# A change to a kernel

A Trainium2 kernel in raw Bass. Each change is traced through the code before it is run; then its result is given, and at the end why.

## The inputs

From the reference program:

~~~python
D_MODEL = 1024
BATCH = 1
SEQ = 512
DEPTH = 1
DEC_BATCH = 8
DEC_SEQ = 16
PAST_LEN = 512
CHUNK = 64
Q_BLOCK = 128
HEAD_DIM = 64
A_HEADS = 8
A_KV_HEADS = 2
A_REP = A_HEADS // A_KV_HEADS
IDX_HEADS = 4
IDX_DIM = 64
TOPK_MAX = 256
B_HEADS = 8
N_BRANCH = 2
ROPE_THETA = 10000.0
N_EXPERTS = 16
N_GROUPS = 4
EXP_PER_GROUP = N_EXPERTS // N_GROUPS
TOP_K = 2
D_EXPERT = 512
RMS_EPS = 1e-6
A_WIDTH = A_HEADS * HEAD_DIM
B_WIDTH = B_HEADS * HEAD_DIM
IN_SIZES = (A_WIDTH, A_KV_HEADS * HEAD_DIM, A_KV_HEADS * HEAD_DIM, IDX_HEADS * IDX_DIM, IDX_DIM,
            IDX_HEADS, B_WIDTH, B_WIDTH, B_WIDTH, N_BRANCH * D_MODEL)
N_IN = sum(IN_SIZES)
kernel_name = "hybrid_dsa_stickbreak_moe_stream_step"
_drawn_inputs = setup_inputs
def setup_inputs(seed: int = 0) -> dict:
    key = jax.random.key(seed)
    ks = jax.random.split(key, 24)
    def nrm(k, shape, scale):
        return jax.random.normal(k, shape, jnp.float32) * scale
    return {
        "x_prompt": nrm(ks[0], (BATCH, SEQ, D_MODEL), 1.0),
        "x_sample": nrm(ks[1], (DEC_BATCH, DEC_SEQ, D_MODEL), 1.0),
        "cache_a_k": nrm(ks[2], (DEPTH, DEC_BATCH, PAST_LEN, A_KV_HEADS, HEAD_DIM), 1.0),
        "cache_a_v": nrm(ks[3], (DEPTH, DEC_BATCH, PAST_LEN, A_KV_HEADS, HEAD_DIM), 1.0),
        "cache_idx_k": nrm(ks[4], (DEPTH, DEC_BATCH, PAST_LEN, IDX_DIM), 1.0),
        "cache_b_k": nrm(ks[5], (DEPTH, DEC_BATCH, PAST_LEN, B_HEADS, HEAD_DIM), 1.0),
        "cache_b_v": nrm(ks[6], (DEPTH, DEC_BATCH, PAST_LEN, B_HEADS, HEAD_DIM), 1.0),
        "c_prompt": nrm(ks[7], (BATCH, D_MODEL), 1.0),
        "c_sample": nrm(ks[8], (DEC_BATCH, D_MODEL), 1.0),
        "norm1_g": 1.0 + nrm(ks[9], (DEPTH, D_MODEL), 0.02),
        "norm2_g": 1.0 + nrm(ks[10], (DEPTH, D_MODEL), 0.02),
        "w_ada": nrm(ks[11], (DEPTH, D_MODEL, 6 * D_MODEL), 0.5 * D_MODEL ** -0.5),
        "b_ada": nrm(ks[12], (DEPTH, 6 * D_MODEL), 0.01),
        "w_in": nrm(ks[13], (DEPTH, D_MODEL, N_IN), D_MODEL ** -0.5),
        "qn_g": 1.0 + nrm(ks[14], (DEPTH, HEAD_DIM), 0.02),
        "kn_g": 1.0 + nrm(ks[15], (DEPTH, HEAD_DIM), 0.02),
        "w_branch_a": nrm(ks[16], (DEPTH, A_WIDTH, D_MODEL), A_WIDTH ** -0.5),
        "w_branch_b": nrm(ks[17], (DEPTH, B_WIDTH, D_MODEL), B_WIDTH ** -0.5),
        "w_out": nrm(ks[18], (DEPTH, D_MODEL, D_MODEL), D_MODEL ** -0.5),
        "w_router": nrm(ks[19], (D_MODEL, N_EXPERTS), D_MODEL ** -0.5),
        "b_router": nrm(ks[20], (N_EXPERTS,), 0.01),
        "w_exp_gate": nrm(ks[21], (DEPTH, N_EXPERTS, D_MODEL, D_EXPERT), D_MODEL ** -0.5),
        "w_exp_up": nrm(ks[22], (DEPTH, N_EXPERTS, D_MODEL, D_EXPERT), D_MODEL ** -0.5),
        "w_exp_down": nrm(ks[23], (DEPTH, N_EXPERTS, D_EXPERT, D_MODEL), D_EXPERT ** -0.5),
    }
def setup_inputs(seed=0):
    import zlib
    import numpy as np
    out = dict(_drawn_inputs(seed))
    spreads = {}
    factors = {'norm1_g': 2.948, 'qn_g': 8.0, 'kn_g': 3.014}
    for name, (base, spread) in spreads.items():
        noise = np.random.default_rng([zlib.crc32(name.encode()), seed]).standard_normal(out[name].shape)
        drawn = base * np.exp(spread * noise) if base else spread * noise
        out[name] = __import__('jax').numpy.asarray(drawn.astype(out[name].dtype))
    for name, factor in factors.items():
        out[name] = (out[name] * factor).astype(out[name].dtype)
    return out
~~~

## The kernel

This version passes the check below. Parts that the changes do not touch are left out, as marked.

~~~python
from contextlib import ExitStack
import numpy as np
import concourse.bass as bass
from concourse import mybir
F32 = mybir.dt.float32
BF16 = mybir.dt.bfloat16
I32 = mybir.dt.int32
U32 = mybir.dt.uint32
ALU = mybir.AluOpType
ACT = mybir.ActivationFunctionType
X = mybir.AxisListType.X
P = 128
D = 1024
KD = D // P
SEQ = 512
DEC_B, DEC_S, PAST = 8, 16, 512
NT = SEQ // P + DEC_B * DEC_S // P
TOK = NT * P
SMP = NT - 1
HD = 64
# ... lines 21 to 24 left out
NE, NG, EPG = 16, 4, 4
# ... lines 26 to 29 left out
EPS = 1e-6
# ... lines 31 to 34 left out
BIG = 1e30
OUT_OF_REACH = -3.0e38
# ... lines 37 to 44 stand in the diff
NSLAB = 4
O_F = NSLAB * SLAB
O_QB = O_F + 5120
O_KB = O_QB + 2560
O_VB = O_KB + 2560
O_VA = O_VB + 2560
O_OA = O_VA + 640
# ... lines 52 to 58 stand in the diff
O_ST = O_MB + 960
O_TMP = O_ST + 180
N_TMP = 9830
MEM = O_TMP + N_TMP
def host_constants():
    i = np.arange(P)
    ident = np.eye(P, dtype=np.float32)
    neg_tri = -(i[:, None] >= i[None, :]).astype(np.float32)
    neg_ones = -np.ones((P, P), np.float32)
    own = (i[:, None] // DEC_S) == (i[None, :] // DEC_S)
    own_batch = np.where(own, 0.0, OUT_OF_REACH).astype(np.float32)
    cf = np.zeros((P, NCF), np.float32)
# ... lines 71 to 86 stand in the diff
    cb[:, 256:384] = np.where((i[None, :] // CHUNK) <= (i[:, None] // CHUNK), 0.0, -BIG)
    cb[:, 384:512] = (i[:, None] < i[None, :])
# ... lines 89 to 104 left out
def build(nc, a, o, scratch):
    ctx = ExitStack()
    with ctx:
        def sem(name):
            return ctx.enter_context(nc.semaphore(name))
        mem = ctx.enter_context(nc.sbuf_tensor("mem", [P, MEM], F32))
        ps = ctx.enter_context(nc.psum_tensor("ps", [P, 8 * 512], F32))
        def view(at, n, pat=None, **dims):
            v = mem[:, at:at + n]
            return v if pat is None else v.rearrange(pat, **dims)
        def bview(at, n, pat=None, **dims):
# ... lines 116 to 123 left out
        slab_no = {s: n for n, s in enumerate(slabs)}
# ... lines 125 to 140 left out
        ident = view(O_CF, 128)
        neg_tri = view(O_CF + 128, 128)
        neg_ones = view(O_CF + 256, 128)
# ... lines 144 to 155 stand in the diff
        before_b = bview(O_CB + 192, 128)
        ones_b = bview(O_CB + 256, 128)
# ... lines 158 to 162 left out
        st = O_ST
# ... lines 164 to 212 left out
        sg = [[view(O_TMP + 7168 + 640 * i + 320 * j, 320) for j in range(2)] for i in range(2)]
        gb = [[view(O_TMP + 8448 + 640 * i + 320 * j, 320) for j in range(2)] for i in range(2)]
# ... lines 215 to 226 stand in the diff
            R4[name] = view(rt + 20 * n, 20, "p (t g) -> p t g", t=NT)
        rt += 160
# ... lines 229 to 237 left out
        den = view(rt + 40, 5); rden = view(rt + 45, 5)
        ew = [view(rt + 50 + 5 * i, 5) for i in range(2)]
# ... lines 240 to 268 stand in the diff
            return ps[:, 512 * i:512 * i + n]
        xp = a["x_prompt"].rearrange("b s d -> (b s) d")
# ... lines 271 to 276 stand in the diff
        rows2["y"] = (o[0].rearrange("b s d -> (b s) d"), o[1].rearrange("b s d -> (b s) d"))
        def out_rows(name, t):
# ... lines 279 to 282 left out
        def slab_moves(s, n):
# ... lines 284 to 302 left out
            if s[0] in ("ak", "av"):
                v = f.rearrange("p (b c n) -> p b c n", b=DEC_B, c=4)
                src = a["cache_a_k" if s[0] == "ak" else "cache_a_v"][0].rearrange("b (c p) h d -> b p c (h d)", p=P)
# ... lines 306 to 419 left out
        def result(eng, key):
            eng.wait_ge(full[place[key][0]], nfull[key])
            return bank(place[key][0])
# ... lines 423 to 432 left out
        m9_st, kb_st, h2_st = ((m9_st0, m9_st1), (kb_st0, kb_st1),
                                      (h2_st0, h2_st1))
        ro_st = (ro_st0, ro_st1)
        act_did, dve_did, pool_did = sem("act_did"), sem("dve_did"), sem("pool_did")
        (s9_ready, s9T_ready, m9_raw, m9_ready, h_sums, h_ready, sq_ready, ss10_ready,
         rms10_ready, ro_ready, qibd_ready, relu_used, kbt_ready, vb_ready, mask_ready) = (
            sem(n) for n in "s9_ready s9T_ready m9_raw m9_ready h_sums h_ready sq_ready ss10_ready "
                            "rms10_ready ro_ready qibd_ready relu_used "
                            " kbt_ready vb_ready mask_ready".split())
        (qabd_ready, nmax_ready, exp_ready, prob_ready, pT_act, pT_dve, av_done) = (
            sem(n) for n in " qabd_ready nmax_ready exp_ready prob_ready pT_act pT_dve av_done".split())
        (qbbd_ready, z_full, l_ready, sp_ready, cum_full, att_ready, kcT_act, kcT_dve, bv_done, ob_ready, ob_full,
         zq_full, zq_ready) = (
            sem(n) for n in "qbbd_ready z_full l_ready sp_ready cum_full att_ready kcT_act kcT_dve bv_done ob_ready "
                            "ob_full zq_full zq_ready".split())
        (sg_ready, gb_ready, merged, merge_read, x1_ready, sum2_ready, h2_ready, h2T_ready, e_in, e_out,
         sel_ready, jobs_ready, slots_ready, wo_done) = (
# ... lines 450 to 462 stand in the diff
        class Own:
            def __init__(self, eng, s):
# ... lines 465 to 468 left out
            def settle(self):
                self.eng.wait_ge(self.s, self.n)
        def bcast(v, shape, axis):
            return v.unsqueeze(axis).broadcast_to(shape)
# ... lines 473 to 487 left out
        def _(sp):
# ... lines 489 to 491 left out
            for j in range(4):
                q = slice(32 * j, 32 * j + 32)
                for dst, src, n in ((b9, a["b_ada"], 12), (g9[:, 0:2, :], a["norm1_g"], 2), (g9[:, 2:4, :], a["norm2_g"], 2)):
                    row = src.rearrange("a (i j n) -> a j i n", i=n, j=4)[:, j]
                    sp.dma_start(dst[q], row.broadcast_to([32, n, P])).then_inc(bg_ld, 16)
            for n, s in enumerate(slabs):
                if n >= NSLAB:
                    sp.wait_ge(slab_used, n - NSLAB + 1)
                for dst, src in slab_moves(s, n):
                    sp.dma_start(dst, src).then_inc(slab_ld[n % NSLAB], 16)
                if n == NSLAB - 1:
                    sp.dma_start(xt[:, 0:SMP, :], xp.rearrange("(t p) n -> p t n", p=P)).then_inc(x_ld, 16)
                    sp.dma_start(xt[:, SMP, :], xs).then_inc(x_ld, 16)
                    ada_rows(sp, 0, 4, m9_first_st)
                    sp.wait_ge(m9_first_st, 64)
                    spread(sp, bc1, 0, 2048, bc1_ld, bc1_prompt_ld)
                if n == NSLAB:
                    sp.dma_start(view(O_CB, NCB // 2), a["const_b"]).then_inc(cb_ld, 16)
                if s == ("brb",):
                    sp.wait_ge(bv_done, NB)
# ... lines 512 to 539 stand in the diff
            for t in range(NT):
                sp.wait_ge(e_out, 100 + t + 1)
                sp.dma_start(out_rows("y", t), yc[t]).then_inc(out_st, 16)
            sp.wait_ge(out_st, 16 * NT)
        @block.gpsimd
        def _(pool):
# ... lines 546 to 548 left out
            for i, n in enumerate(("qn_g", "kn_g")):
                lo, hi = (0, AH) if i == 0 else (AH, AH + AKV)
                for h in range(lo, hi):
                    pool.dma_start(gains[:, h, :], a[n].broadcast_to([P, HD])).then_inc(rot_ld, 16)
# ... lines 553 to 590 left out
            for i in range(16):
                m, h = i // 2, i % 2
                pool.wait_ge(gb_ready, i + 1)
                g.tensor_tensor(mergedT[:, m, 320 * h:320 * h + 320], gb[i % 2][0], gb[i % 2][1],
                                ALU.add).then_inc(merged, 1)
# ... lines 596 to 633 stand in the diff
            pool.wait_ge(ro_st[1], 64)
# ... lines 635 to 637 left out
        def _(act):
# ... lines 639 to 827 left out
            for t in range(NT + 2):
                if t < NT:
# ... lines 830 to 832 left out
                    s.activation(rstd2[:, t:t + 1], ssum2[:, t:t + 1], ACT.Sqrt, scale=1.0 / D, bias=eps).then_inc(sum2_ready, 1)
                if t >= 2:
# ... lines 835 to 837 left out
                    for h in range(2):
# ... lines 839 to 841 left out
                        act.sem_inc(free[place[("h2T", u, h)][0]], 1)
# ... lines 843 to 878 stand in the diff
        @block.vector
        def _(dve):
            own = Own(dve, dve_did)
            v = nc.vector
            def step(ins):
                own(ins)
                own.settle()
# ... lines 886 to 910 left out
            for t in range(NT):
                x_ = tok[:, t, 0:960].rearrange("p (h d) -> p h d", d=HD)
# ... lines 913 to 934 left out
            for h in range(IH):
                for par in range(2):
                    src = featT[HD * (h % 2):HD * (h % 2) + HD, 5 + h // 2, SEQ:TOK].rearrange(
# ... lines 938 to 986 left out
            for r_ in range(REP):
                for g in range(AKV):
                    dst = qa_bd[HD * g:HD * g + HD, :, HD * g + DEC_S * r_:HD * g + DEC_S * r_ + DEC_S]
                    src = featT[HD * g:HD * g + HD, r_, SEQ:TOK].rearrange("p (b q) -> p b q", b=DEC_B)
# ... lines 991 to 1110 left out
                    dve.sem_inc(free[place[("wo", t, n)][0]], 1)
# ... lines 1112 to 1127 left out
                read(("lg", t), v.tensor_copy(R3["lg"][:, t, :], r[:, 0:NE]))
# ... lines 1129 to 1136 left out
            lg, aff, bi, ing, bm, oh1, oh2, pr, sb, t1, t2 = (R3[k] for k in "lg aff bi ing bm oh1 oh2 pr sb t1 t2".split())
# ... lines 1138 to 1141 left out
            dve.sem_inc(e_in, 1)
            dve.wait_ge(e_out, 100)
# ... lines 1144 to 1150 stand in the diff
            own(v.tensor_tensor(R4["q"], b4[:, :, :, 0], b4[:, :, :, 1], ALU.min))
            own(v.tensor_tensor(R4["r"], b4[:, :, :, 2], b4[:, :, :, 3], ALU.max))
# ... lines 1153 to 1179 left out
            own(v.tensor_tensor(sel_b, oh1, oh2, ALU.add))
            own.settle()
# ... lines 1182 to 1191 stand in the diff
                own(v.tensor_copy(dst[:, 0:d], src[:, 0:d]))
                own(v.tensor_tensor(dst[:, d:NE], src[:, d:NE], src[:, 0:NE - d], ALU.add))
# ... lines 1194 to 1231 stand in the diff
                step(v.tensor_reduce(aw[i], t2, X, ALU.add))
            step(v.tensor_tensor(den, aw[0], aw[1], ALU.add))
# ... lines 1234 to 1278 stand in the diff
                step(v.scalar_tensor_tensor(c, y2[t][:, 1, :], ew[1][:, t:t + 1], y2[t][:, 0, :], ALU.mult, ALU.add))
                step(v.tensor_tensor(c, c, g2[t == SMP], ALU.mult))
                v.tensor_tensor(c, c, x1[:, t, :], ALU.add).then_inc(e_out, 1)
        @block.tensor
        def _(pe):
            mm, tr = nc.tensor.matmul, nc.tensor.transpose
            def slab_wait(s):
                n = slab_no[s]
                pe.wait_ge(slab_ld[n % NSLAB], landed[n])
# ... lines 1288 to 1292 left out
            def turn4(dst, blocks):
                for k, b in enumerate(blocks):
                    last = tr(dst[:, P * k:P * k + P], b, ident)
                return last
# ... lines 1297 to 1406 left out
            def scores(i):
# ... lines 1408 to 1410 left out
                if i < BH:
                    hs = slice(HD * (i % 2), HD * (i % 2) + HD)
                    for c in (0, 1, 3, 2):
                        at, w = zcol[c], SEQ - P * c
# ... lines 1415 to 1427 left out
            def cumulate(i):
                z, e = zreg(i), (ebuf_p if i < BH else ebuf_s)[i % 2]
                pe.wait_ge(sp_ready, i + 1)
                if i < BH:
                    for c in range(4):
                        at, w = zcol[c], SEQ - P * c
                        last = mm(z[:, at:at + w], neg_tri, e[:, at:at + w], start=False, stop=True, skip_group_check=True)
                        for c2 in range(c + 1, 4):
                            w2 = SEQ - P * c2
                            last = mm(z[:, at + w - w2:at + w], neg_ones, e[:, zcol[c2]:zcol[c2] + w2], start=False, stop=True,
                                      skip_group_check=True)
# ... lines 1439 to 1522 left out
            def values(u):
# ... lines 1524 to 1534 left out
                else:
                    for c in range(NC_KEYS + 1):
                        w = cav[:, un[1], c, :] if c < NC_KEYS else va[:, SMP, :]
                        last = mm(b[:, 0:P], w, probT[u % 2][:, c, :], start=(c == 0), stop=(c == NC_KEYS),
                                  skip_group_check=True)
# ... lines 1540 to 1560 left out
            def pair_scores(i):
# ... lines 1562 to 1566 left out
                for lo, w in ((0, PAST), (PAST, P)):
                    for j in range(NPAIR):
                        keys = kbT[:, j, SEQ:TOK] if lo else kcT[i % 2][:, j, :]
                        last = mm(zreg(i)[32 * j:32 * j + 32, lo:lo + w], qb_bd[:, b_, j, :], keys, start=True, stop=True,
                                  skip_group_check=True)
# ... lines 1572 to 1630 left out
            for t in range(NT + 3):
# ... lines 1632 to 1639 left out
                if t == NT - 1:
                    result(pe, ("wo", NT - 1, 1))
# ... lines 1642 to 1648 stand in the diff
            mm(b[:, 0:NT * NE], before_b, sel_b, start=True, stop=False, skip_group_check=True)
            for t in range(NT - 1):
# ... lines 1651 to 1657 left out
            filled("cnt", last)
# ... lines 1659 to 1718 stand in the diff
def _out_shapes():
# ... lines 1720 to 1724 left out
def kernel(**inputs):
# ... lines 1726 to 1731 left out
    for name, arr in given.items():
        arrays[f"in_{name}"] = arr
        a[name] = nc.dram_tensor(f"in_{name}", arr.shape, mybir.dt.from_np(arr.dtype), kind="ExternalInput").ap()
# ... lines 1735 to 1741 stand in the diff
~~~

## The check

Each version is built for the chip and then run in the instruction-level simulator with its race detector on. The run must end, and the outputs must be finite and agree with the reference within bounds. A version can fail by a data race, a semaphore race, a deadlock, NaN or inf, wrong values, a read of memory that it has not written, or a refusal by the build. The simulator fills memory that was never written with NaN and refuses most reads of bytes that still belong to an earlier tile.

## Change 1, to the kernel above

~~~diff
--- before.py
+++ after.py
@@ -37,8 +37,9 @@
 TAKEN = -3.39e38
 TAKEN_BELOW = -3.2e38
 COL = dict(qa=0, kvq=512, kiwi=1024, qb=1092, kb=1604, vb=2116, gl=2628)
-JOBS = 26
-PAIRS = JOBS // 2
+UNIT = 64
+UNITS = NE + 2 * TOK // UNIT
+HALF = D // 2
 NCOND = 1 + DEC_B
 EXP_LN_SET = 6
 SLAB = 4096
@@ -52,7 +53,7 @@
 O_OB = O_OA + 2560
 O_H = O_OB + 2560
 O_CF = O_H + 5120
-NCF = 5 * 128 + 16 + 16 + 3 * JOBS + 4 * NT + 2
+NCF = 5 * 128 + 16 + 16 + 3 * UNITS + 4 * NT + 3
 O_CB = O_CF + NCF
 NCB = 5 * 128 + 2 * 8 * 128
 O_MB = O_CB + NCB // 2
@@ -71,16 +72,17 @@
     cf[:, 0:512] = np.concatenate([ident, neg_tri, neg_ones, own_batch], 1)
     cf[:, 512:528] = np.arange(16)
     cf[:, 528:544] = np.arange(16) // EPG
-    cf[:, 544:544 + JOBS] = np.arange(JOBS)
-    cf[:, 544 + JOBS] = EPS
-    c = 545 + JOBS
+    cf[:, 544:544 + UNITS] = np.arange(UNITS)
+    cf[:, 544 + UNITS] = EPS
+    c = 545 + UNITS
     token = np.repeat(np.arange(TOK).reshape(NT, P).T, 2, axis=1)
-    cf[:, c:c + 2 * NT] = token
-    cf[:, c + 2 * NT:c + 4 * NT] = 2 * token + np.tile([0, 1], NT)
+    cf[:, c:c + 2 * NT] = 2 * token
+    cf[:, c + 2 * NT:c + 4 * NT] = 4 * token + 2 * np.tile([0, 1], NT)
     c += 4 * NT
-    cf[:, c:c + JOBS] = P * (1 + np.arange(JOBS))
-    cf[:, c + JOBS:c + 2 * JOBS] = 2 * TOK + P * np.arange(JOBS) + i[:, None]
-    cf[:, c + 2 * JOBS:c + 2 * JOBS + P] = np.arange(P)
+    cf[:, c:c + UNITS] = UNIT * (1 + np.arange(UNITS))
+    cf[:, c + UNITS:c + 2 * UNITS] = 2 * (2 * TOK + UNIT * np.arange(UNITS) + i[:, None] % UNIT)
+    cf[:, c + 2 * UNITS:c + 2 * UNITS + P] = np.arange(P) % UNIT
+    cf[:, c + 2 * UNITS + P] = i // UNIT
     cb = np.zeros((P, NCB), np.float32)
     cb[:, 0:128] = ident
     cb[:, 128:256] = np.where(i[:, None] < i[None, :], 0.0, -BIG)
@@ -144,12 +146,13 @@
         own_batch = view(O_CF + 384, 128)
         iota_e = view(O_CF + 512, 16)
         group_e = view(O_CF + 528, 16)
-        iota_j = view(O_CF + 544, JOBS)
-        eps = view(O_CF + 544 + JOBS, 1)
-        at = O_CF + 545 + JOBS
+        iota_j = view(O_CF + 544, UNITS)
+        eps = view(O_CF + 544 + UNITS, 1)
+        at = O_CF + 545 + UNITS
         entry_token, entry_row = view(at, 2 * NT), view(at + 2 * NT, 2 * NT)
-        job_end, empty_row = view(at + 4 * NT, JOBS), view(at + 4 * NT + JOBS, JOBS)
-        iota_p = view(at + 4 * NT + 2 * JOBS, P)
+        job_end, empty_row = view(at + 4 * NT, UNITS), view(at + 4 * NT + UNITS, UNITS)
+        iota_p = view(at + 4 * NT + 2 * UNITS, P)
+        row_half = view(at + 4 * NT + 2 * UNITS + P, 1)
         ident_b = bview(O_CB, 128)
         later_b = bview(O_CB + 64, 128)
         chunk_b = bview(O_CB + 128, 128)
@@ -215,12 +218,12 @@
         h2 = [view(O_TMP + 7168 + 1024 * i, 1024) for i in range(2)]
         wr = view(O_OB, 128, "p (k n) -> p k n", k=KD)
         sq_junk = view(O_OB + 128, 1024)
-        h2T = [view(24576 + 1024 * i, 1024, "p (k t) -> p k t", k=KD) for i in range(2)]
+        h2T = [view(29824 + 1024 * i, 1024, "p (k t) -> p k t", k=KD) for i in range(2)]
         rt = O_TMP + 4096
         R3 = {}
         for n, name in enumerate("lg aff bi ing bm oh1 oh2 pr sb t1 t2".split()):
             R3[name] = view(rt + 80 * n, 80, "p (t e) -> p t e", t=NT)
-        R3["lg"] = view(O_OB + 1152, 80, "p (t e) -> p t e", t=NT)
+        R3["lg"] = view(34816, 80, "p (t e) -> p t e", t=NT)
         rt += 880
         R4 = {}
         for n, name in enumerate("p q r s m1 u v m2".split()):
@@ -240,29 +243,29 @@
         slotf = view(rt + 60, 10, "p (t i) -> p t i", t=NT)
         entry_job, entry_pos = view(rt + 70, 10), view(rt + 250, 10)
         at_pos = view(O_TMP, 10 * P, "p (c q) -> p c q", q=P)
-        in_job = view(O_TMP + 6144, 10 * 3 * JOBS, "p (c a j) -> p c a j", a=3, j=JOBS)
-        dest = view(O_TMP + 1280, JOBS)
-        cnt = view(rt + 80, 16); nt = [view(rt + 96 + 16 * i, 16) for i in range(2)]
+        in_job = view(O_TMP + 7168 - 30 * UNITS, 10 * 3 * UNITS, "p (c a j) -> p c a j", a=3, j=UNITS)
+        dest = view(O_TMP + 1280, UNITS)
+        cnt = view(rt + 80, 16); nt = view(rt + 96, 16)
         ends = [view(rt + 128 + 16 * i, 16) for i in range(2)]; base = view(rt + 160, 16)
-        ejf = view(rt + 176, JOBS); eji = view(rt + 202, JOBS).bitcast(I32)
-        prf = view(rt + 228, PAIRS); prs = view(rt + 241, 1); pri = view(rt + 242, 1).bitcast(I32)
-        idj = [view(rt + 244 + i, 1).bitcast(U32) for i in range(2)]
-        idd = [view(rt + 246 + i, 1).bitcast(U32) for i in range(2)]
         brb = view(rt + 274, 16)
         sel_b = bview(rt + 290, 80, "p (t e) -> p t e", t=NT)
-        cmp = view(rt + 330, JOBS * NE, "p (j e) -> p j e", j=JOBS)
-        ids = view(rt + 330 + JOBS * NE, 2 * (JOBS + 2), "p (j a) -> p j a", a=2).bitcast(U32)
-        assert rt + 330 + JOBS * NE + 2 * (JOBS + 2) <= O_TMP + 6144
-        mw_at = [n % NSLAB for n in (slab_no[("bra",)], slab_no[("brb",)], slab_no[("wo", 0)], slab_no[("wo", 1)])] + [4, 5]
-        mw = [view(i * SLAB, SLAB) for i in mw_at]
-        o_x = 24576
-        hx = [view(o_x + 1024 * i, 1024) for i in range(2)]
-        hxT = [view(o_x + 2048 + 1024 * i, 1024, "p (k t) -> p k t", k=KD) for i in range(2)]
-        sil = [view(o_x + 4096 + 512 * i, 512) for i in range(2)]
-        hid = [view(o_x + 5120 + 512 * i, 512) for i in range(2)]
-        hidT = [view(o_x + 6144 + 512 * i, 512, "p (k t) -> p k t", k=4) for i in range(2)]
-        yj = [view(o_x + 7168 + 1024 * i, 1024) for i in range(2)]
-        assert o_x + 9216 <= O_H
+        found = view(rt + 330, 2 * NT * UNITS, "p (c j) -> p c j", j=UNITS)
+        over = view(rt + 330, NE * 9, "p (e k) -> p e k", k=9)
+        assert rt + 330 + 2 * NT * UNITS <= O_TMP + 7168 - 30 * UNITS
+        ids = view(st, 2 * (UNITS + TOK // UNIT + 2), "p (j a) -> p j a", a=2).bitcast(U32)
+        unit_n = view(st + 96, NE).bitcast(I32)
+        unit_0 = view(st + 112, NE).bitcast(I32)
+        idx_in, idx_out = (view(st + 128 + i, 1).bitcast(U32) for i in range(2))
+        mw_at = [SLAB * (slab_no[("bra",)] % NSLAB), SLAB * (slab_no[("brb",)] % NSLAB), O_QB, O_QB + SLAB,
+                 SLAB * (slab_no[("wo", 0)] % NSLAB), SLAB * (slab_no[("wo", 1)] % NSLAB), O_F, O_QB + 2 * SLAB, O_TMP + N_TMP - SLAB]
+        assert O_QB + 3 * SLAB <= 33792 and rt + 330 <= O_TMP + N_TMP - SLAB
+        mw = [view(i, SLAB) for i in mw_at]
+        hx = view(O_TMP, HALF)
+        hxT = view(O_TMP + 512, HALF, "p (c r) -> p c r", r=P)
+        sil = [view(O_TMP + 1024 + 128 * i, 128) for i in range(2)]
+        hid = [view(O_TMP + 1280 + 128 * i, 128) for i in range(2)]
+        hidT = [view(O_TMP + 1536 + 128 * i, 128) for i in range(2)]
+        yj = view(33792, HALF)
         y2 = [view(2048 * t, 2048, "p (i n) -> p i n", i=2) for t in range(NT)]
         yc = [view(2048 * NT + 1024 * t, 1024) for t in range(NT)]
         def bank(i, n=512):
@@ -271,6 +274,7 @@
         xs = a["x_sample"].rearrange("b s d -> (b s) d")
         w_in, w_ada = a["w_in"][0], a["w_ada"][0]
         modd, h2d, yd = scratch
+        h2_halves, y_halves = (r.rearrange("r (h n) -> (r h) n", h=2) for r in (h2d, yd))
         rows2 = {n: (o[i].rearrange("l b s h d -> (l b s) (h d)"), o[j].rearrange("l b s h d -> (l b s) (h d)"))
                  for n, i, j in (("ak", 2, 7), ("av", 3, 8), ("bk", 5, 10), ("bv", 6, 11))}
         rows2["ix"] = (o[4].rearrange("l b s d -> (l b s) d"), o[9].rearrange("l b s d -> (l b s) d"))
@@ -450,13 +454,14 @@
             sem(n) for n in "sg_ready gb_ready merged merge_read x1_ready sum2_ready h2_ready h2T_ready e_in "
                             "e_out sel_ready jobs_ready slots_ready wo_done".split())
         gx_ld = [sem(f"gate_half_loaded{g}") for g in range(2)]
-        mw_ld = [sem(f"mw_ld{i}") for i in range(6)]
-        mw_free = [sem(f"mw_free{i}") for i in range(6)]
-        (idj_ready, hx_ld, hx_free, xT_full, xT_act, xT_dve, gate_full, up_full, sil_done, hid_done, hT_full,
-         hidT_done, down_full, y_act, y_dve, y_st) = (
-            [sem(f"{n}{i}") for i in range(2)] for n in
-            "idj_ready hx_ld hx_free xT_full xT_act xT_dve gate_full up_full sil_done hid_done hidT_full "
-            "hidT_done down_full y_act y_dve y_st".split())
+        w_ld = [sem(f"expert_part_loaded{i}") for i in range(9)]
+        gate_used, up_used, down_used = sem("gate_used"), sem("up_used"), sem("down_used")
+        wr_ld, brb_ld = sem("wr_ld"), sem("brb_ld")
+        idx_in_ready, idx_out_ready, hx_ld, x_full, x_act, x_dve, h2_all = (
+            sem(n) for n in "idx_in_ready idx_out_ready hx_ld x_full x_act x_dve h2_all".split())
+        gate_full, up_full, sil_done, hid_done, hT_full, hidT_done = (
+            [sem(f"{n}{i}") for i in range(2)] for n in "gate_full up_full sil_done hid_done hT_full hidT_done".split())
+        down_full, y_act, y_dve, y_st = (sem(n) for n in "down_full y_act y_dve y_st".split())
         held = {e: sem(f"held_{e}") for e in ("act", "dve", "pe", "pool")}
         a_half, y_all = sem("a_half"), sem("y_all")
         y_ld = [sem(f"y_loaded{t}") for t in range(NT)]
@@ -512,28 +517,28 @@
                     sp.wait_ge(rows_st, 160)
                     for g in range(2):
                         sp.dma_start(gx[g], by_k(w_in, COL["gl"] + D * g + 512, 512)).then_inc(gx_ld[g], 16)
-            def expert_part(k, e):
-                w = k % 3
-                src = a[("w_exp_gate", "w_exp_up", "w_exp_down")[w]][0, e].rearrange("a (k p) n -> p (a k) n", p=P)
-                sp.dma_start(mw[k].rearrange("p (k n) -> p k n", k=4 if w == 2 else KD), src).then_inc(mw_ld[k], 16)
+            def expert_part(e, w):
+                k = 3 * (e % 3) + w
+                src = a[("w_exp_gate", "w_exp_up", "w_exp_down")[w]][0, e].rearrange("(k p) n -> p k n", p=P)
+                sp.dma_start(mw[k].rearrange("p (k n) -> p k n", k=4 if w == 2 else KD), src).then_inc(w_ld[k], 16)
             sp.wait_ge(merge_read, 1)
-            for k in range(3):
-                if k == 2:
-                    sp.wait_ge(wo_done, 1)
-                expert_part(k, slice(0, 1))
-            sp.wait_ge(jobs_ready, 1)
-            for p in range(2):
-                sp.wait_ge(hx_ld[p], 16)
-            e = nc.sync.value_load(eji[0:1, 1:2], min_val=0, max_val=NE - 1)
-            for k in range(3, 6):
-                expert_part(k, bass.ds(e, 1))
-            pairs = nc.sync.value_load(pri[0:1, 0:1], min_val=NE // 2, max_val=PAIRS)
-            with sp.Fori(1, pairs) as i:
-                for p in range(2):
-                    e = nc.sync.value_load(eji[0:1, bass.ds(2 * i + p, 1)], min_val=0, max_val=NE - 1)
-                    for k in range(3 * p, 3 * p + 3):
-                        sp.wait_ge(mw_free[k], i)
-                        expert_part(k, bass.ds(e, 1))
+            for w in range(3):
+                expert_part(0, w)
+            expert_part(1, 0)
+            sp.wait_ge(wo_done, 1)
+            expert_part(1, 1)
+            expert_part(1, 2)
+            expert_part(2, 0)
+            sp.wait_ge(e_in, 1)
+            expert_part(2, 1)
+            sp.wait_ge(slots_ready, 1)
+            sp.wait_ge(h2_st[0], 48)
+            sp.wait_ge(h2_st[1], 32)
+            expert_part(2, 2)
+            for e in range(3, NE):
+                for w, part_used in enumerate((gate_used, up_used, down_used)):
+                    sp.wait_ge(part_used, e - 2)
+                    expert_part(e, w)
             sp.wait_ge(y_all, 1)
             for t in range(NT):
                 sp.dma_start(y2[t], yd[2 * P * t:2 * P * t + 2 * P, :].rearrange("(p i) n -> p i n", i=2)).then_inc(y_ld[t], 16)
@@ -596,38 +601,42 @@
             pool.wait_ge(merge_read, 1)
             pool.dma_start(x1[:, 0:SMP, :], xp.rearrange("(t p) n -> p t n", p=P)).then_inc(x1_ld, 16)
             pool.dma_start(x1[:, SMP, :], xs).then_inc(x1_ld, 16)
-            pool.dma_start(wr, a["w_router"].rearrange("(k p) n -> p k n", k=KD)).then_inc(y_st[1], 16)
+            pool.dma_start(wr, a["w_router"].rearrange("(k p) n -> p k n", k=KD)).then_inc(wr_ld, 16)
             for t in range(NT):
                 pool.wait_ge(h2_ready, t + 1)
                 pool.dma_start(h2d[P * t:P * t + P, :], h2[t % 2]).then_inc(h2_st[t % 2], 16)
             pool.wait_ge(h2_ready, NT)
             spread(pool, g2, 5120, 1024, g2_ld)
-            pool.dma_start(brb, a["b_router"].unsqueeze(0).broadcast_to([P, NE])).then_inc(y_st[0], 16)
+            pool.dma_start(brb, a["b_router"].unsqueeze(0).broadcast_to([P, NE])).then_inc(y_st, 16)
             pool.wait_ge(slots_ready, 1)
             pool.wait_ge(h2_st[0], 48)
             pool.wait_ge(h2_st[1], 32)
             def hold(sm, v):
                 pool.wait_ge(sm, v)
                 pool.sem_inc(held["pool"], 1)
-            for p in range(2):
-                pool.indirect_dma_start(hx[p], None, h2d,
-                                        bass.IndirectOffsetOnAxis(ap=ids[:, p, 0:1], axis=0)).then_inc(hx_ld[p], 16)
-            pool.wait_ge(jobs_ready, 1)
-            pairs = g.value_load(pri[0:1, 0:1], min_val=NE // 2, max_val=PAIRS)
-            with pool.Fori(0, pairs) as i:
-                for p in range(2):
-                    hold(hx_free[p], i + 1)
-                    hold(idj_ready[p], i + 1)
-                    pool.indirect_dma_start(hx[p], None, h2d,
-                                            bass.IndirectOffsetOnAxis(ap=idj[p], axis=0)).then_inc(hx_ld[p], 16)
-                for p in range(2):
-                    hold(y_act[p], i + 2)
-                    hold(y_dve[p], 2 * i + 3)
-                    pool.indirect_dma_start(yd, bass.IndirectOffsetOnAxis(ap=idd[p], axis=0),
-                                            yj[p], None).then_inc(y_st[p], 16)
-            for p in range(2):
-                hold(y_st[p], pairs * 16 + 16)
-                hold(hx_ld[p], pairs * 16 + 16)
+            def gather(u, n):
+                g.tensor_copy(idx_in, ids[:, u, 0:1].rearrange("p j a -> p (j a)")).then_inc(idx_in_ready, 1)
+                hold(idx_in_ready, n)
+                pool.indirect_dma_start(hx, None, h2_halves,
+                                        bass.IndirectOffsetOnAxis(ap=idx_in, axis=0)).then_inc(hx_ld, 16)
+            gather(slice(0, 1), 1)
+            pool.wait_ge(x_full, 1)
+            gather(slice(1, 2), 2)
+            for e in range(NE):
+                n = g.value_load(unit_n[0:1, e:e + 1], min_val=1, max_val=TOK // UNIT)
+                at = g.value_load(unit_0[0:1, e:e + 1], min_val=0, max_val=UNITS - 1)
+                with pool.Fori(0, n) as i:
+                    u = at + i
+                    hold(x_full, u + 2)
+                    gather(bass.ds(u + 2, 1), u + 3)
+                    hold(y_act, u + 1)
+                    hold(y_dve, u + 1)
+                    g.tensor_copy(idx_out, ids[:, bass.ds(u, 1), 1:2].rearrange("p j a -> p (j a)")).then_inc(idx_out_ready, 1)
+                    hold(idx_out_ready, u + 1)
+                    pool.indirect_dma_start(y_halves, bass.IndirectOffsetOnAxis(ap=idx_out, axis=0), yj,
+                                            None).then_inc(y_st, 16)
+            hold(y_st, (at + n) * 16 + 16)
+            hold(hx_ld, (at + n) * 16 + 32)
             pool.sem_inc(y_all, 1)
             pool.wait_ge(rows_st, 160)
             pool.wait_ge(ro_st[0], 96)
@@ -843,36 +852,27 @@
                     act.sem_inc(h2T_ready, 1)
             act.wait_ge(e_in, 1)
             s.activation(R3["aff"], R3["lg"], ACT.Exp).then_inc(e_out, 100)
-            for p in range(2):
-                act.sem_inc(y_act[p], 1)
-            act.wait_ge(jobs_ready, 1)
-            act.wait_ge(xT_full[0], 1)
-            act.sem_inc(hx_free[0], 1)
-            s.activation(hxT[0][:, 0:4, :], bank(0).rearrange("p (k q) -> p k q", k=4), ACT.Copy).then_inc(xT_act[0], 1)
-            pairs = s.value_load(pri[0:1, 0:1], min_val=NE // 2, max_val=PAIRS)
-            with act.Fori(0, pairs) as i:
-                def hold(sm, v):
-                    act.wait_ge(sm, v)
-                    act.sem_inc(held["act"], 1)
-                def seen(sm, v, now_free):
-                    act.wait_ge(sm, v)
-                    act.sem_inc(now_free, 1)
-                def turn_x(p, n):
-                    seen(xT_full[p], n, hx_free[p])
-                    s.activation(hxT[p][:, 0:4, :], bank(0).rearrange("p (k q) -> p k q", k=4), ACT.Copy).then_inc(xT_act[p], 1)
-                def silu(p):
-                    seen(gate_full[p], i + 1, mw_free[3 * p])
-                    s.activation(sil[p], bank(2), ACT.Silu).then_inc(sil_done[p], 1)
-                def down(p):
-                    seen(down_full[p], i + 1, mw_free[3 * p + 2])
-                    hold(y_st[p], i * 16 + 16)
-                    s.activation(yj[p][:, 0:512], bank((5, 7)[p]), ACT.Copy).then_inc(y_act[p], 1)
-                silu(0)
-                turn_x(1, i + 1)
-                silu(1)
-                down(0)
-                turn_x(0, i + 2)
-                down(1)
+            def hold(sm, val):
+                act.wait_ge(sm, val)
+                act.sem_inc(held["act"], 1)
+            def turn_x():
+                s.activation(hxT[:, 0:2, :], bank(0)[:, 0:2 * P].rearrange("p (c r) -> p c r", c=2), ACT.Copy).then_inc(x_act, 1)
+            act.wait_ge(x_full, 1)
+            turn_x()
+            for e in range(NE):
+                n = s.value_load(unit_n[0:1, e:e + 1], min_val=1, max_val=TOK // UNIT)
+                at = s.value_load(unit_0[0:1, e:e + 1], min_val=0, max_val=UNITS - 1)
+                with act.Fori(0, n) as i:
+                    u = at + i
+                    for c in range(2):
+                        hold(gate_full[c], u + 1)
+                        s.activation(sil[c], bank(1 + 2 * c, 128), ACT.Silu).then_inc(sil_done[c], 1)
+                    hold(x_full, u + 2)
+                    turn_x()
+                    hold(down_full, u + 1)
+                    hold(y_st, u * 16 + 16)
+                    s.activation(yj[:, 0:256], bank(7)[:, 0:256], ACT.Copy).then_inc(y_act, 1)
+                act.sem_inc(gate_used, 1)
             for t in range(NT):
                 act.wait_ge(y_ld[t], 16)
                 s.activation(y2[t][:, 0, :], y2[t][:, 0, :], ACT.Copy, scale=ew[0][:, t:t + 1]).then_inc(a_half, 1)
@@ -1144,7 +1144,7 @@
             step(v.tensor_reduce(rsm, aff, X, ALU.add))
             step(v.reciprocal(rrc, rsm))
             step(v.tensor_tensor(aff, aff, bcast(rrc, full3, 2), ALU.mult))
-            dve.wait_ge(y_st[0], 16)
+            dve.wait_ge(y_st, 16)
             step(v.tensor_tensor(bi, aff, bcast(brb, full3, 1), ALU.add))
             b4 = bi.rearrange("p t (g e) -> p t g e", e=EPG)
             own(v.tensor_tensor(R4["p"], b4[:, :, :, 0], b4[:, :, :, 1], ALU.max))
@@ -1182,10 +1182,11 @@
             dve.sem_inc(sel_ready, 1)
             r = result(dve, "cnt")
             step(v.tensor_copy(cnt, r[:, 0:NE]))
-            step(v.memset(nt[0], 1.0))
-            for k in range(1, NT):
-                step(v.scalar_tensor_tensor(nt[k % 2], cnt, float(P * k), nt[(k - 1) % 2], ALU.is_gt, ALU.add))
-            njobs = nt[(NT - 1) % 2]
+            wide = [P, NE, 9]
+            step(v.tensor_tensor(over, bcast(job_end[:, 0:9], wide, 1), bcast(cnt, wide, 2), ALU.is_lt))
+            step(v.tensor_reduce(nt, over, X, ALU.add))
+            step(v.tensor_scalar(nt, nt, 1.0, None, ALU.add))
+            njobs = nt
             step(v.tensor_copy(ends[0], njobs))
             for k, d in enumerate((1, 2, 4, 8)):
                 src, dst = ends[k % 2], ends[(k + 1) % 2]
@@ -1194,38 +1195,33 @@
                 own.settle()
             end = ends[0]
             step(v.tensor_tensor(base, end, njobs, ALU.subtract))
-            step(v.tensor_scalar(base, base, float(P), None, ALU.mult))
+            own(v.tensor_copy(unit_n, njobs))
+            own(v.tensor_copy(unit_0, base))
+            own.settle()
+            dve.sem_inc(jobs_ready, 1)
+            step(v.tensor_scalar(base, base, float(UNIT), None, ALU.mult))
             r = result(dve, "pre")
             step(v.tensor_tensor(sb, r[:, 0:NT * NE].rearrange("p (t e) -> p t e", t=NT), bcast(base, full3, 1), ALU.add))
             for i, oh in enumerate((oh1, oh2)):
                 step(v.tensor_tensor(t2, sb, oh, ALU.mult))
                 step(v.tensor_reduce(slotf[:, :, i], t2, X, ALU.add))
-            entries, wide = slotf.rearrange("p t i -> p (t i)"), [P, 2 * NT, JOBS]
-            found = cmp.rearrange("p j e -> p (j e)")[:, 0:2 * NT * JOBS].rearrange("p (c j) -> p c j", j=JOBS)
+            entries, wide = slotf.rearrange("p t i -> p (t i)"), [P, 2 * NT, UNITS]
             step(v.tensor_tensor(found, bcast(job_end, wide, 1), bcast(entries, wide, 2), ALU.is_le))
             step(v.tensor_reduce(entry_job, found, X, ALU.add))
-            own(v.scalar_tensor_tensor(entry_pos, entry_job, -float(P), entries, ALU.mult, ALU.add))
+            own(v.scalar_tensor_tensor(entry_pos, entry_job, -float(UNIT), entries, ALU.mult, ALU.add))
             step(v.tensor_tensor(in_job[:, :, 2, :], bcast(iota_j, wide, 1), bcast(entry_job, wide, 2), ALU.is_equal))
             own(v.tensor_tensor(in_job[:, :, 0, :], in_job[:, :, 2, :], bcast(entry_token, wide, 2), ALU.mult))
             own(v.tensor_tensor(in_job[:, :, 1, :], in_job[:, :, 2, :], bcast(entry_row, wide, 2), ALU.mult))
             own(v.tensor_tensor(at_pos, bcast(iota_p, [P, 2 * NT, P], 1), bcast(entry_pos, [P, 2 * NT, P], 2), ALU.is_equal))
             own.settle()
             dve.sem_inc(entries_ready, 1)
-            step(v.tensor_tensor(cmp, bcast(end, [P, JOBS, NE], 1), bcast(iota_j, [P, JOBS, NE], 2), ALU.is_le))
-            step(v.tensor_reduce(ejf, cmp, X, ALU.add))
-            step(v.tensor_scalar(ejf, ejf, float(NE - 1), None, ALU.min))
-            own(v.tensor_copy(eji, ejf))
-            step(v.tensor_scalar(prf, iota_j.rearrange("p (j a) -> p j a", a=2)[:, :, 0], end[:, NE - 1:NE], None, ALU.is_lt))
-            step(v.tensor_reduce(prs, prf, X, ALU.add))
-            step(v.tensor_copy(pri, prs))
-            dve.sem_inc(jobs_ready, 1)
-            r = result(dve, "slots")[:, 0:3 * JOBS].rearrange("p (a j) -> p a j", a=3)
-            own(v.memset(ids[:, JOBS:JOBS + 2, :], 0))
-            own(v.tensor_copy(ids[:, 0:JOBS, 0], r[:, 0, :]))
+            r = result(dve, "slots")[:, 0:3 * UNITS].rearrange("p (a j) -> p a j", a=3)
+            own(v.memset(ids[:, UNITS:UNITS + 2, :], 0))
+            own(v.tensor_scalar(ids[:, 0:UNITS, 0], r[:, 0, :], row_half, None, ALU.add))
             step(v.tensor_tensor(dest, r[:, 2, :], empty_row, ALU.mult))
             step(v.tensor_tensor(dest, r[:, 1, :], dest, ALU.subtract))
             step(v.tensor_tensor(dest, dest, empty_row, ALU.add))
-            step(v.tensor_copy(ids[:, 0:JOBS, 1], dest))
+            step(v.tensor_scalar(ids[:, 0:UNITS, 1], dest, row_half, None, ALU.add))
             dve.sem_inc(slots_ready, 1)
             for i, oh in enumerate((oh1, oh2)):
                 step(v.tensor_tensor(t2, aff, oh, ALU.mult))
@@ -1234,45 +1230,31 @@
             step(v.reciprocal(rden, den))
             for i in range(2):
                 step(v.tensor_tensor(ew[i], aw[i], rden, ALU.mult))
-            for p in range(2):
-                dve.sem_inc(y_dve[p], 1)
-            dve.wait_ge(xT_full[0], 1)
-            v.tensor_copy(hxT[0][:, 4:8, :], bank(1).rearrange("p (k q) -> p k q", k=4)).then_inc(xT_dve[0], 1)
-            pairs = v.value_load(pri[0:1, 0:1], min_val=NE // 2, max_val=PAIRS)
-            with dve.Fori(0, pairs) as i:
-                def hold(sm, val):
-                    dve.wait_ge(sm, val)
-                    dve.sem_inc(held["dve"], 1)
-                def turn_x(p, n):
-                    hold(xT_full[p], n)
-                    v.tensor_copy(hxT[p][:, 4:8, :], bank(1).rearrange("p (k q) -> p k q", k=4)).then_inc(xT_dve[p], 1)
-                def hidden(p):
-                    hold(sil_done[p], i + 1)
-                    dve.wait_ge(up_full[p], i + 1)
-                    dve.sem_inc(mw_free[3 * p + 1], 1)
-                    v.tensor_tensor(hid[p], sil[p], bank(3), ALU.mult).then_inc(hid_done[p], 1)
-                def turn_h(p):
-                    hold(hT_full[p], i + 1)
-                    v.tensor_copy(hidT[p], bank(4).rearrange("p (k q) -> p k q", k=4)).then_inc(hidT_done[p], 1)
-                def down(p):
-                    hold(down_full[p], i + 1)
-                    hold(y_st[p], i * 16 + 16)
-                    v.tensor_copy(idd[p], ids[:, bass.ds(2 * i + p, 1), 1:2].rearrange("p j a -> p (j a)")).then_inc(y_dve[p], 1)
-                    v.tensor_copy(yj[p][:, 512:1024], bank((6, 3)[p])).then_inc(y_dve[p], 1)
-                def next_ids(p):
-                    hold(hx_ld[p], i * 16 + 16)
-                    nxt = ids[:, bass.ds(2 * i + (2 + p), 1), 0:1].rearrange("p j a -> p (j a)")
-                    v.tensor_copy(idj[p], nxt).then_inc(idj_ready[p], 1)
-                next_ids(0)
-                turn_x(1, i + 1)
-                next_ids(1)
-                hidden(0)
-                turn_h(0)
-                hidden(1)
-                down(0)
-                turn_h(1)
-                turn_x(0, i + 2)
-                down(1)
+            def hold(sm, val):
+                dve.wait_ge(sm, val)
+                dve.sem_inc(held["dve"], 1)
+            def turn_x():
+                v.tensor_copy(hxT[:, 2:4, :], bank(0)[:, 2 * P:4 * P].rearrange("p (c r) -> p c r", c=2)).then_inc(x_dve, 1)
+            dve.wait_ge(x_full, 1)
+            turn_x()
+            for e in range(NE):
+                n = v.value_load(unit_n[0:1, e:e + 1], min_val=1, max_val=TOK // UNIT)
+                at = v.value_load(unit_0[0:1, e:e + 1], min_val=0, max_val=UNITS - 1)
+                with dve.Fori(0, n) as i:
+                    u = at + i
+                    for c in range(2):
+                        hold(sil_done[c], u + 1)
+                        hold(up_full[c], u + 1)
+                        v.tensor_tensor(hid[c], sil[c], bank(2 + 2 * c, 128), ALU.mult).then_inc(hid_done[c], 1)
+                        hold(hT_full[c], u + 1)
+                        v.tensor_copy(hidT[c], bank(5 + c, 128)).then_inc(hidT_done[c], 1)
+                    hold(x_full, u + 2)
+                    turn_x()
+                    hold(down_full, u + 1)
+                    hold(y_st, u * 16 + 16)
+                    v.tensor_copy(yj[:, 256:512], bank(7)[:, 256:512]).then_inc(y_dve, 1)
+                dve.sem_inc(up_used, 1)
+                dve.sem_inc(down_used, 1)
             for t in range(NT):
                 dve.wait_ge(a_half, t + 1)
                 c = yc[t]
@@ -1642,7 +1624,7 @@
                     pe.sem_inc(wo_done, 1)
                 if t >= 3:
                     if t == 3:
-                        pe.wait_ge(y_st[1], 16)
+                        pe.wait_ge(wr_ld, 16)
                     router_logits(t - 3)
             pe.wait_ge(sel_ready, 1)
             b = may_fill("pre")
@@ -1659,60 +1641,59 @@
             pe.wait_ge(entries_ready, 1)
             b = may_fill("slots")
             for c in range(2 * NT):
-                last = mm(b[:, 0:3 * JOBS], at_pos[:, c, :], in_job[:, c].rearrange("p a j -> p (a j)"),
+                last = mm(b[:, 0:3 * UNITS], at_pos[:, c, :], in_job[:, c].rearrange("p a j -> p (a j)"),
                           start=(c == 0), stop=(c == 2 * NT - 1))
             filled("slots", last)
             pe.wait_ge(slots_ready, 1)
             pe.wait_ge(jobs_ready, 1)
-            pairs = nc.tensor.value_load(pri[0:1, 0:1], min_val=NE // 2, max_val=PAIRS)
-            pe.wait_ge(hx_ld[0], 16)
-            turn4(bank(0), [hx[0][:, P * k:P * k + P] for k in range(4)])
-            turn4(bank(1), [hx[0][:, P * k:P * k + P] for k in range(4, 8)]).then_inc(xT_full[0], 1)
-            with pe.Fori(0, pairs) as i:
-                def hold(sm, v):
-                    pe.wait_ge(sm, v)
-                    pe.sem_inc(held["pe"], 1)
-                def turn_x(p, n):
-                    hold(hx_ld[p], n * 16)
-                    turn4(bank(0), [hx[p][:, P * k:P * k + P] for k in range(4)])
-                    turn4(bank(1), [hx[p][:, P * k:P * k + P] for k in range(4, 8)]).then_inc(xT_full[p], 1)
-                def project(p, w, b, done):
-                    hold(mw_ld[3 * p + w], i * 16 + 16)
-                    wk = mw[3 * p + w].rearrange("p (k n) -> p k n", k=KD)
-                    for k in range(KD):
-                        last = mm(bank(b), hxT[p][:, k, :], wk[:, k, :], start=(k == 0), stop=(k == KD - 1))
-                    last.then_inc(done, 1)
-                def gate(p):
-                    hold(xT_act[p], i + 1)
-                    hold(xT_dve[p], i + 1)
-                    if p:
-                        hold(sil_done[0], i + 1)
-                    project(p, 0, 2, gate_full[p])
-                def turn_h(p):
-                    hold(hid_done[p], i + 1)
-                    turn4(bank(4), [hid[p][:, P * k:P * k + P] for k in range(4)]).then_inc(hT_full[p], 1)
-                def down(p):
-                    hold(hidT_done[p], i + 1)
-                    hold(mw_ld[3 * p + 2], i * 16 + 16)
-                    hold(y_act[p], i + 1)
-                    if p == 0:
-                        hold(y_dve[0], 2 * i + 1)
-                    wk = mw[3 * p + 2].rearrange("p (k n) -> p k n", k=4)
+            def hold(sm, val):
+                pe.wait_ge(sm, val)
+                pe.sem_inc(held["pe"], 1)
+            def turn_x():
+                turn4(bank(0), [hx[:, P * c:P * c + P] for c in range(4)]).then_inc(x_full, 1)
+            def project(w, b, c, done):
+                for k in range(KD):
+                    x_ = hxT[:, k % 4, UNIT * (k // 4):UNIT * (k // 4) + UNIT]
                     for h in range(2):
-                        for k in range(4):
-                            last = mm(bank(((5, 6), (7, 3))[p][h]), hidT[p][:, k, :], wk[:, k, 512 * h:512 * h + 512], start=(k == 0), stop=(k == 3))
-                    last.then_inc(down_full[p], 1)
-                gate(0)
-                turn_x(1, i + 1)
-                hold(y_dve[1], 2 * i + 1)
-                project(0, 1, 3, up_full[0])
-                gate(1)
-                turn_h(0)
-                project(1, 1, 3, up_full[1])
-                down(0)
-                turn_h(1)
-                turn_x(0, i + 2)
-                down(1)
+                        last = mm(b[UNIT * h:UNIT * h + UNIT, 0:P], x_, w[:, k, 256 * h + P * c:256 * h + P * c + P],
+                                  start=(k == 0), stop=(k == KD - 1), skip_group_check=True)
+                last.then_inc(done, 1)
+            def turn_h(c):
+                tr(bank(5 + c, P), hid[c], ident).then_inc(hT_full[c], 1)
+            def down(w, c):
+                for h in range(2):
+                    for n in range(2):
+                        last = mm(bank(7)[UNIT * n:UNIT * n + UNIT, :], hidT[c][:, UNIT * h:UNIT * h + UNIT],
+                                  w[:, 2 * h + c, 512 * n:512 * n + 512], start=(c == 0 and h == 0), stop=(c == 1 and h == 1),
+                                  skip_group_check=True)
+                return last
+            pe.wait_ge(hx_ld, 16)
+            turn_x()
+            for e in range(NE):
+                n = nc.tensor.value_load(unit_n[0:1, e:e + 1], min_val=1, max_val=TOK // UNIT)
+                at = nc.tensor.value_load(unit_0[0:1, e:e + 1], min_val=0, max_val=UNITS - 1)
+                part = [mw[3 * (e % 3) + w].rearrange("p (k n) -> p k n", k=4 if w == 2 else KD) for w in range(3)]
+                for w in range(2):
+                    pe.wait_ge(w_ld[3 * (e % 3) + w], 16 * (e // 3 + 1))
+                with pe.Fori(0, n) as i:
+                    u = at + i
+                    hold(x_act, u + 1)
+                    hold(x_dve, u + 1)
+                    project(part[0], bank(1), 0, gate_full[0])
+                    project(part[1], bank(2), 0, up_full[0])
+                    project(part[0], bank(3), 1, gate_full[1])
+                    hold(hid_done[0], u + 1)
+                    turn_h(0)
+                    project(part[1], bank(4), 1, up_full[1])
+                    hold(hidT_done[0], u + 1)
+                    pe.wait_ge(w_ld[3 * (e % 3) + 2], 16 * (e // 3 + 1))
+                    down(part[2], 0)
+                    hold(hid_done[1], u + 1)
+                    turn_h(1)
+                    hold(hx_ld, u * 16 + 32)
+                    turn_x()
+                    hold(hidT_done[1], u + 1)
+                    down(part[2], 1).then_inc(down_full, 1)
 _INS = ["x_prompt", "x_sample", "cache_a_k", "cache_a_v", "cache_idx_k", "cache_b_k", "cache_b_v", "c_prompt", "c_sample",
         "norm1_g", "norm2_g", "w_ada", "b_ada", "w_in", "qn_g", "kn_g", "w_branch_a", "w_branch_b", "w_out", "w_router",
         "b_router", "w_exp_gate", "w_exp_up", "w_exp_down"]
@@ -1735,7 +1716,7 @@
     shapes = _out_shapes()
     outs = [nc.dram_tensor(f"out_{i}", s, F32, kind="ExternalOutput").ap() for i, s in enumerate(shapes)]
     scratch = (nc.dram_tensor("mod_rows", (NCOND, 6 * D), F32).ap(), nc.dram_tensor("h2_rows", (TOK, D), F32).ap(),
-               nc.dram_tensor("expert_rows", (2 * TOK + JOBS * P, D), F32).ap())
+               nc.dram_tensor("expert_rows", (2 * TOK + UNITS * UNIT, D), F32).ap())
     build(nc, a, outs, scratch)
     r = run_bass_kernel_spmd(nc, [arrays], core_ids=[0])
     return tuple(r.results[0][f"out_{i}"] for i in range(len(shapes)))
~~~

### Trace

1. The hunks, in order.
 - Constants: `UNIT = 64`, `UNITS = 16 + 1280/64 = 36`, `HALF = 512`, `NCF` grows by 31. The constant rows become half-row numbers, with a new `row_half`.
 - Buffers: `h2T` moves to 29824 and `lg` to 34816. `in_job`, `found`, `over`, `ids`, `unit_n`, `unit_0`, `idx_in` and `idx_out` are placed, nine weight parts replace six, and `hx`, `hxT`, `sil`, `hid`, `hidT` and `yj` are resized.
 - Semaphores: `w_ld[9]`, `gate_used`, `up_used`, `down_used`, `wr_ld`, and single `x_*`, `y_*` and `hx_ld`.
 - SP: 16 experts, each loaded once. Pool: gather and scatter per unit. ACT, DVE and PE: one loop per expert, banks 0 to 7 reassigned.
 - DVE: new unit count. Scratch: `expert_rows` resized.

2. Space. `NCF` = 640+32+108+20+3 = 803; the last column used is 544+36+1+20+72+128 = 801. Offsets: O_QB 21504, O_OA 29824, O_OB 32384, O_H 34944, O_CF 40064, O_CB 40867, O_MB 42211, O_ST 43171, O_TMP 43351, MEM 53181 words = 212,724 bytes. The usable amount is about 212,800 bytes (about 208 KiB), so it fits by about 100 bytes.

3. Do weight parts land on live data? Part 7, 29696..33792, covers `h2T` (29824..31872), `wr` and `sq_junk` (to 33536). `expert_part(2, 1)` waits for `e_in`, which DVE raises once the logits are out. `lg` (34816..34896) and `yj` (33792..34304) lie outside it. Part 8 starts at O_TMP+5734 and covers `h2`, `in_job` and perhaps the end of `found`; SP waits for `slots_ready`, `h2_st[0]` at 48 and `h2_st[1]` at 32. The assert `rt + 330 <= O_TMP + N_TMP - SLAB` keeps the later routing values below it. Part 6 at O_F waits for `wo_done`. The homes of `mergedT` and `g2` are in lines left out; nothing printed shows a clash.

4. Weight reuse. For e = 3 SP waits for `gate_used` >= 1. ACT increments it after `hold(gate_full[1], u + 1)` of expert 0's last unit, so the reads have finished. `up_used` and `down_used` follow `up_full` and `down_full` on DVE likewise. PE waits for 16·(e//3+1): 16 for e = 0..2, 32 for 3..5, 96 for 15, with one load in flight per semaphore. No fault.

5. Unit arithmetic. `over` counts 64(k+1) < cnt for k = 0..8, plus 1: cnt 0 gives 1, 64 gives 1, 65 gives 2, 640 gives 10. The total is at most 36. Reads of `ids` reach u+2 = 37, and slots 36 and 37 are zeroed. The static bound 35+9+2 = 46 fits in 48 columns. `ids` (96 words), the counts (to 128) and the two index words fit in the 180 words of `st`.

6. Index meaning. `iota_p` is 0..63 twice, so partitions q and q+64 get one entry; `row_half` adds 0 or 1. A gather reads half-row 2·token+half; a scatter writes 4·token+2i+half, matching `(r h)`. Empty rows start at 2·1280, below the 2·(1280+2304) half-rows available. Values are exact in fp32.

7. Matrix layout. `hxT[:, k % 4, 64*(k//4):...]` is feature chunk k of 64 tokens. Output half h goes to partitions 64h, columns 256h+128c. After the transpose, `hidT[c]` half h matches down chunk 2h+c. Starts for h = 0 and 1 are in different quadrants, and the Trainium skill's PSUM page confines a `first_mm` clear to the quadrants written. In `down`, start is set once per quadrant pair, and c = 1 accumulates. Values are correct.

8. Pool counts. The first gather gives `hx_ld` 16, then `x_full` 1, the second 32. At u = 0 Pool waits for `x_full` 2 and gathers unit 2. At u = 17 it waits for 19, so unit 18 has been transposed and `hx` and `idx_in` are free. `y_st` begins at 16 from `brb`; unit u's copies wait for 16u+16, and the final wait is 16·total+16. The final `hx_ld` is 16·total+32, matching total+2 gathers. `idx_out` is rewritten only after `y_act`, which lies behind the previous scatter. No deadlock appears.

9. PE against readers of its banks. Bank 0 is rewritten after `x_act` and `x_dve`; banks 1 to 4 after `hid_done`; 5 and 6 after `hidT_done`. For bank 7, PE's former holds on `y_act` and `y_dve` are gone. At unit u, `down(part[2], 0)` follows `hid_done[0]` >= u+1. That product comes after DVE's bank 7 copy of u-1 on its queue, and it needs `sil_done[0]`, whose Silu comes after ACT's copy. ACT and DVE are strict FIFO, but whether the later completion covers the earlier read is not spelled out in those words for these two. This is a weak order, not a proven fault.

10. ACT against DVE in one bank. Before, ACT read bank 0 and DVE bank 1, and outputs were split over (5, 6) and (7, 3). Now ACT runs `s.activation(hxT[:, 0:2, :], bank(0)[:, 0:2 * P]...` and DVE runs `v.tensor_copy(hxT[:, 2:4, :], bank(0)[:, 2 * P:4 * P]...`. Is there a wait between them? For the first unit both do only `wait_ge(x_full, 1)`, and one PE increment releases both. Neither waits for the other's `x_act` or `x_dve`. Both touch all 128 partitions of bank 0.

11. The same holds for output: ACT reads `bank(7)[:, 0:256]` and DVE `bank(7)[:, 256:512]`, both released by `down_full` >= u+1 and `y_st` >= 16u+16. At u = 0 those are 1 and 16 for both engines; at u = 17 they are 18 and 288. No semaphore separates the pair in any trip.

12. Does a pair of reads matter? The Trainium skill's PSUM page says ScalarE and VectorE accesses to one bank and quadrant together raise `PSUM_COLLISION`, read against read included, even at disjoint columns, and that wrong data can come back. Disjoint halves therefore do not close the suspicion. The `sil` and up reads use different banks (1 and 2, 3 and 4), so they are clean.

13. Weighing. Space, indices, weights and counts close. The removed bank 7 holds are a possible fault only. The paired ACT and DVE reads of bank 0, met first at the opening unit, and of bank 7 in every unit have no order between them and break the bank rule. The forecast is a PSUM bank conflict, reported as a race; the doubt is whether the detector counts two reads as one.

Verdict before the run: it fails with a data race (chance of passing: 40 in 100).

### Result

The version failed with a data race.

~~~text
PsumBankConflict: PSUM bank conflict (core 0): Activation READ(ps) and the earlier DVE READ(ps) both use PSUM bank 0, partitions 0-31, and nothing orders them: the earlier instruction is DVE instruction #668 and engine Activation is only synchronized with DVE instructions through #659.
Prior Instruction I-5316 : DVE TensorCopy wait:S[x_full]>=1 out=[dt.float32@mem_set+44119:[[53181, 128], [1, 256]]] in=[dt.float32@ps_set+256:[[4096, 128], [1, 256]]]  update:S[x_dve]++1
[cut]
~~~

## Trying a fix

Steps 10 to 12 found it: Activation's bank 0 READ meets DVE #668, the I-5316 copy updating x_dve, synchronized only through #659. The same slip sits in bank 7. DVE must wait for x_act and y_act; no spare bank exists.

~~~diff
--- before.py
+++ after.py
@@ -1237,4 +1237,5 @@
                 v.tensor_copy(hxT[:, 2:4, :], bank(0)[:, 2 * P:4 * P].rearrange("p (c r) -> p c r", c=2)).then_inc(x_dve, 1)
             dve.wait_ge(x_full, 1)
+            hold(x_act, 1)
             turn_x()
             for e in range(NE):
@@ -1250,7 +1251,9 @@
                         v.tensor_copy(hidT[c], bank(5 + c, 128)).then_inc(hidT_done[c], 1)
                     hold(x_full, u + 2)
+                    hold(x_act, u + 2)
                     turn_x()
                     hold(down_full, u + 1)
                     hold(y_st, u * 16 + 16)
+                    hold(y_act, u + 1)
                     v.tensor_copy(yj[:, 256:512], bank(7)[:, 256:512]).then_inc(y_dve, 1)
                 dve.sem_inc(up_used, 1)
~~~

The opening copy raises x_act to 1, unit u's to u+2, and its output copy raises y_act to u+1, so each DVE read follows ACT's. ACT never waits for the DVE copy that waits for it, so no cycle forms. The y_act hold also puts ACT's bank 7 read before the later hid_done[0]. What remains is that the run stopped at the first bank 0 pair, so a later fault may have been hidden. Chance of passing: 83 in 100.

The patched version passed the check.

The run confirms the x_act and y_act order in the simulator; the patched version was not run on a chip. It cures the fault and gives up the overlap of the paired copies. The bank 7 hold was not tested alone. "ACT never waits for the DVE copy that waits for it" is false: ACT's later Silus wait for that copy through `x_dve` and PE's `gate_full`. There is no cycle, because the copy waits only for an earlier ACT copy.

## Why change 1 failed

The Trainium skill's PSUM page gives the rule: two engines may not access one bank and 32-partition quadrant together, read against read included. Before the change ACT read `bank(0)` and DVE `bank(1)`, and the outputs were likewise in separate banks. On a chip the harm comes when the reads overlap: that page reports `PSUM_COLLISION` on 20/20 executes for ScalarE-read with VectorE-read, mostly with wrong data.

The trace in hindsight. The forecast was right, by the real cause. Steps 10 and 12 decided it. MEM 53181 also stands in the message, and about 100 bytes are spare.

Step 3 leaned on unseen points: the homes of `mergedT` and `g2`. The result settles the doubt of step 13: the detector does count two reads. The pair of step 11 is ordered in the patched version. So is ACT's side of the bank 7 order doubted in step 9: DVE waits for `y_act` before its own copy, and the next `hid_done[0]` comes later on DVE's queue. PE still has no hold of its own on `y_act` or `y_dve`. That version passed the simulator, which settles nothing for a chip.

To carry over. When a change puts two engines' PSUM accesses into one bank, check that a semaphore wait, direct or through a chain, orders the two instructions on each shared bank and quadrant; disjoint columns and reads on both sides do not excuse it.
